# A change to a kernel

A Trainium2 kernel in Tile for eight cores. Each change is traced through the code before it is run; then its result is given, and at the end why.

## The inputs

From the reference program:

~~~python
D_MODEL = 1024
BATCH = 1
SEQ = 512
DEPTH = 2
N_EVEN = (DEPTH + 1) // 2
N_ODD = DEPTH // 2
ATTN_HEADS = 4
QK_DIM = 64
V_DIM = 2 * QK_DIM
ATTN_WIDTH = ATTN_HEADS * V_DIM
Q_BLOCK = 128
LRU_WIDTH = D_MODEL // 2
LRU_HEADS = 4
LRU_HEAD_DIM = LRU_WIDTH // LRU_HEADS
CONV_WIDTH = 4
LRU_C = 8.0
LRU_MIN_RAD = 0.9
LRU_MAX_RAD = 0.999
Q_COLS = ATTN_HEADS * 2 * QK_DIM
K_COLS = ATTN_HEADS * 2 * QK_DIM
V_COLS = ATTN_WIDTH
IN_COLS = Q_COLS + K_COLS + V_COLS + 2 * LRU_WIDTH
MIX_WIDTH = ATTN_WIDTH + LRU_WIDTH
FOURIER_GROUPS = 4
FOURIER_GROUP_DIM = D_MODEL // FOURIER_GROUPS
D_FF = -(-8 * D_MODEL // (3 * 256)) * 256
EPS = 1e-6
kernel_name = 'hybrid_diffattn_rglru_fnet_encoder'
_drawn_inputs = setup_float32
def setup_float32(seed: int = 0) -> dict:
    key = jax.random.key(0)
    ks = jax.random.split(key, 24)
    f32 = jnp.float32
    D = D_MODEL
    nrm = lambda k, shape, s: jax.random.normal(k, shape, f32) * s
    gain = lambda k, shape: 1.0 + 0.05 * jax.random.normal(k, shape, f32)
    rad2 = jax.random.uniform(ks[20], (N_EVEN, 2, LRU_WIDTH), f32,
                              LRU_MIN_RAD ** 2, LRU_MAX_RAD ** 2)
    a0 = jnp.sqrt(rad2)
    return {
        'x': jax.random.normal(ks[0], (BATCH, SEQ, D), f32),
        'ln_mix_pre': gain(ks[1], (DEPTH, D)),
        'ln_mix_post': gain(ks[2], (DEPTH, D)),
        'ln_ffn_pre': gain(ks[3], (DEPTH, D)),
        'ln_ffn_post': gain(ks[4], (DEPTH, D)),
        'w_in': nrm(ks[5], (N_EVEN, D, IN_COLS), D ** -0.5),
        'w_mix_out': nrm(ks[6], (N_EVEN, MIX_WIDTH, D), MIX_WIDTH ** -0.5),
        'lambda_q1': nrm(ks[7], (N_EVEN, QK_DIM), 0.1),
        'lambda_k1': nrm(ks[8], (N_EVEN, QK_DIM), 0.1),
        'lambda_q2': nrm(ks[9], (N_EVEN, QK_DIM), 0.1),
        'lambda_k2': nrm(ks[10], (N_EVEN, QK_DIM), 0.1),
        'attn_subln': gain(ks[11], (N_EVEN, V_DIM)),
        'conv_w': nrm(ks[12], (N_EVEN, CONV_WIDTH, LRU_WIDTH), CONV_WIDTH ** -0.5),
        'conv_b': nrm(ks[13], (N_EVEN, LRU_WIDTH), 0.01),
        'lru_w_a': nrm(ks[14], (N_EVEN, 2, LRU_HEADS, LRU_HEAD_DIM, LRU_HEAD_DIM), LRU_HEAD_DIM ** -0.5),
        'lru_b_a': nrm(ks[15], (N_EVEN, 2, LRU_WIDTH), 0.01),
        'lru_w_i': nrm(ks[16], (N_EVEN, 2, LRU_HEADS, LRU_HEAD_DIM, LRU_HEAD_DIM), LRU_HEAD_DIM ** -0.5),
        'lru_b_i': nrm(ks[17], (N_EVEN, 2, LRU_WIDTH), 0.01),
        'lru_lambda': jnp.log(a0) - jnp.log1p(-a0),
        'w_fourier_out': nrm(ks[18], (N_ODD, D, D), D ** -0.5),
        'w_ffn_gate': nrm(ks[19], (DEPTH, D, D_FF), D ** -0.5),
        'w_ffn_up': nrm(ks[21], (DEPTH, D, D_FF), D ** -0.5),
        'w_ffn_down': nrm(ks[22], (DEPTH, D_FF, D), D_FF ** -0.5),
    }
def setup_float32(seed=0):
    import zlib
    import numpy as np
    out = dict(_drawn_inputs(seed))
    spreads = {}
    factors = {'lambda_q2': 5.371,
     'lambda_k2': 26.618,
     'lru_b_a': 51.938,
     'lru_b_i': 31.575,
     'lambda_q1': 64.0,
     'lambda_k1': 64.0}
    for name, (base, spread) in spreads.items():
        noise = np.random.default_rng([zlib.crc32(name.encode()), seed]).standard_normal(out[name].shape)
        drawn = base * np.exp(spread * noise) if base else spread * noise
        out[name] = __import__('jax').numpy.asarray(drawn.astype(out[name].dtype))
    for name, factor in factors.items():
        out[name] = (out[name] * factor).astype(out[name].dtype)
    return out
def setup_inputs():
    return {k: jnp.asarray(v).astype(jnp.bfloat16) for k, v in setup_float32(0).items()}
~~~

## The kernel

This version passes the check below. Lines that stand in the diff are not repeated here, as marked.

~~~python
import numpy as np
import ml_dtypes
import concourse.bass as bass
from concourse import mybir
BF = mybir.dt.bfloat16
F32 = mybir.dt.float32
I16 = mybir.dt.int16
ACT = mybir.ActivationFunctionType
OP = mybir.AluOpType
GROUPS = [list(range(8))]
ALL = ("core_a", "core_b", "hbm")
def input_shard_spec():
    return {
        "w_ffn_gate": (None, None, ALL),
        "w_ffn_up": (None, None, ALL),
    }
def _bf(a):
    return np.ascontiguousarray(a).astype(ml_dtypes.bfloat16)
# ... lines 19 to 30 stand in the diff
    fd = np.zeros((128, 2, 2, 256))
    for c in range(2):
        fd[:, c, 0, :] = np.cos(ang)[128 * c : 128 * c + 128] / 16.0
        fd[:, c, 1, :] = -np.sin(ang)[128 * c : 128 * c + 128] / 16.0
    t["c_fd"] = _bf(fd)
    fs = np.zeros((8, 128, 4, 128))
    for c in range(8):
        s = 64 * c + np.arange(64)
        tt = 4 * p[:, None] + np.arange(4)[None, :]
        a = 2 * np.pi * ((tt[:, :, None] * s[None, None, :]) % 512) / 512.0
        fs[c, :, :, :64] = np.cos(a) / np.sqrt(512.0)
        fs[c, :, :, 64:] = np.sin(a) / np.sqrt(512.0)
    t["c_fs"] = _bf(fs)
    return t
def kernel(tc, ins, outs):
    nc = tc.nc
    with (
        tc.sbuf_pool(name="const", bufs=1) as cp,
        tc.sbuf_pool(name="wts", bufs=1) as wp,
        tc.sbuf_pool(name="work", bufs=1) as sp,
        tc.psum_pool(name="ps", bufs=1) as pp,
# ... lines 52 to 67 stand in the diff
        return nc.sync.dma_start(out=o, in_=i)
    def sload(o, i):
# ... lines 70 to 83 stand in the diff
    wv = wp.tile([128, 8, 128], BF, name="wv")
    wcol(wxr[:], head * 128 + 1536, 128)
# ... lines 86 to 99 stand in the diff
        sload(
            rows[37 + k : 38 + k, :].rearrange("o (d p) -> o d p", d=2),
# ... lines 102 to 107 stand in the diff
        src = ins[nm][0, :, :, :, :].rearrange("d h p c -> d (h p) c")
        sload(t[:], src[:, bass.ds(head * 128, 128), bass.ds(par * 64, 64)].rearrange("d p c -> p d c"))
    lam4 = cp.tile([128, 4, 64], BF, name="lam4")
    for k, nm in enumerate(("lambda_q1", "lambda_k1", "lambda_q2", "lambda_k2")):
        sload(lam4[:, k, :], ins[nm][0:1, :].to_broadcast([128, 64]))
    xres = sp.tile([128, 512], BF, name="xres")
    for h in range(2):
        sload(xres[64 * h : 64 * h + 64, :], x[0, bass.ds(pid * 64, 64), 512 * h : 512 * h + 512])
    gpost = {}
    for l in range(2):
        for nm in ("ln_mix_post", "ln_ffn_post"):
            t = cp.tile([128, 512], BF, name=f"{nm}{l}")
            for h in range(2):
# ... lines 121 to 134 stand in the diff
            src = ins[nm][l, :, :].rearrange("(k p) n -> p k n", p=128)
# ... lines 136 to 290 stand in the diff
            )
    v = sp.tile([128, 512], BF, name="v")
    def softmax_exp(i):
        pex[i] = sp.tile([128, 512], BF, name=f"pe{i}")
# ... lines 295 to 330 stand in the diff
    rrecv = sp.tile([128, 4, 64], BF, name="rrecv")
    def exchange(items):
        with tc.collective(replica_groups=GROUPS, shared_outs=[o for o, _, _ in items], sems=len(items)) as cc:
            sems = list(cc.sems)
            for (o, i, kw), rs in zip(items, sems):
                inc = cc.remote_dma_broadcast_einops(o, i, remote_sem=rs, **kw)
# ... lines 337 to 344 stand in the diff
    lv = cp.tile([128, 6], F32, name="lv")
    for k in range(2):
        ve.tensor_tensor_reduce(
# ... lines 348 to 362 stand in the diff
        ident[:, 0:64].unsqueeze(1).to_broadcast([128, 2, 64]),
        1.0,
        ident[:, 64:128].unsqueeze(1).to_broadcast([128, 2, 64]),
        OP.mult,
# ... lines 367 to 433 stand in the diff
            ve.tensor_tensor(
                snd[:].rearrange("p (j h) f -> p j h f", j=2),
                pt[:, 0:256].rearrange("p (j h f) -> p j h f", j=2, h=2),
                g.rearrange("p (h j) -> p j h", h=2)[:, 2 * c : 2 * c + 2, :].unsqueeze(3).to_broadcast([128, 2, 2, 64]),
                OP.mult,
            )
            r = sp.tile([128, 8, 4, 64], BF, name=f"rcv{l}{c}", tag=f"rcv{c}")
            rcv.append(r)
# ... lines 442 to 453 stand in the diff
                start=first,
                stop=last,
            )
        for b in range(4):
            for t in range(3):
                for kd in range(2):
                    mm(kd, t, 0, b, b == 0, False)
        hr, items = [], []
        for t in range(3):
# ... lines 463 to 469 stand in the diff
            ve.tensor_tensor(
                hs[0:m, :, :].rearrange("p s f -> p (s f)"), sg_[0:m, :], ps[1, t][0:m, :], OP.mult
            )
            r = sp.tile([128, 8, 64], BF, name=f"hr{l}{t}", tag=f"hr{t}")
            hr.append(r)
# ... lines 475 to 491 stand in the diff
    exchange(
        [
            (xg[h][:], hn[64 * h : 64 * h + 64, :], dict(repeat="R (p q) c -> S (R p) q c", sizes={"q": 4}))
# ... lines 495 to 516 stand in the diff
        else:
            act.activation(dst, psq[:], ACT.Copy)
    fT = sp.tile([128, 8, 64], BF, name="fT")
    for hf in range(2):
        psf = bank(2 + hf)
        for kk in range(4):
            k = 4 * hf + kk
            gq, e = k // 2, k % 2
            for n in range(4):
# ... lines 526 to 532 stand in the diff
                )
        dst = fT[:, 4 * hf : 4 * hf + 4, :].rearrange("p k c -> p (k c)")
        if hf == 0:
# ... lines 536 to 547 stand in the diff
        cs = slice(256 * c, 256 * c + 256)
        x4 = sp.tile([128, 256], BF, name=f"x4{c}")
        ve.scalar_tensor_tensor(x4[:], w[:, cs], r1, x3[:, cs], OP.mult, OP.add)
        o = sp.tile([128, 8, 256], BF, name=f"og{c}", tag=f"rcv{c}")
        og.append(o)
        items.append((o[:], x4[:], dict(repeat="R p c -> S p R c")))
    exchange(items)
    for c in range(2):
        for h in range(2):
            (nc.sync if h else nc.scalar).dma_start(
                out=out[0, :, 512 * h + 256 * c : 512 * h + 256 * c + 256].rearrange("(r p) c -> p r c", p=64),
                in_=og[c][64 * h : 64 * h + 64, :, :],
            )
~~~

## The check

Each version is built for the chip and then run in the instruction-level simulator with its race detector on. The run must end, and the outputs must be finite and agree with the reference within bounds. A version can fail by a data race, a semaphore race, a deadlock, NaN or inf, wrong values, a read of memory that it has not written, or a refusal by the build. The simulator fills memory that was never written with NaN and refuses most reads of bytes that still belong to an earlier tile. Tile gives a tile its slot at its first write; tiles of one tag take their slots in the order in which the code first writes them, while other ready work may be reordered; a deadlock over slots is found when the kernel is built.

## Change 1, to the kernel above

~~~diff
--- before.py
+++ after.py
@@ -19,12 +19,12 @@
 def _tables():
     p = np.arange(128)
     t = {}
-    per = np.zeros((8, 128, 257))
+    t["c_id"] = _bf(np.eye(128))
+    per = np.zeros((8, 128, 129))
     for c in range(8):
-        per[c, :, 0:128] = np.eye(128)
         for m in range(128):
-            per[c, 64 * (c % 2) + m % 64, 128 + m] = 1.0
-        per[c, :, 256] = 8.0 * 2.0 ** (-2.0 * (c // 2 + 1))
+            per[c, 64 * (c % 2) + m % 64, m] = 1.0
+        per[c, :, 128] = 8.0 * 2.0 ** (-2.0 * (c // 2 + 1))
     t["c_per"] = _bf(per)
     d = np.arange(256)
     ang = 2 * np.pi * ((d[:, None] * d[None, :]) % 256) / 256.0
@@ -52,16 +52,18 @@
         nc.allow_non_contiguous_dma(reason="small strided parameter loads"),
         nc.allow_low_precision(reason="bf16 activations"),
         tc.manual_schedule(
-            engines={mybir.EngineType.PE, mybir.EngineType.Activation, mybir.EngineType.SP}
+            engines={
+                mybir.EngineType.PE,
+                mybir.EngineType.Activation,
+                mybir.EngineType.SP,
+                mybir.EngineType.DVE,
+            }
         ),
     ):
         _emit(tc, nc, ins, outs[0], cp, wp, sp, pp)
 def _emit(tc, nc, ins, out, cp, wp, sp, pp):
     act, ve, pe, gp = nc.scalar, nc.vector, nc.tensor, nc.gpsimd
     tab = {k: nc.inline_tensor(v, name=k) for k, v in _tables().items()}
-    pid = nc.partition_id()
-    head = pid // 2
-    par = pid % 2
     def bank(k, dt=F32):
         return pp.tile([128, 512] if dt == F32 else [128, 1024], dt, name=f"bk{k}", tag=f"bk{k}")
     def load(o, i):
@@ -70,14 +72,52 @@
         return nc.gpsimd.dma_start(out=o, in_=i)
     def table(name):
         act.preload_act_table_set(name)
+    def after(later, earlier):
+        tc.add_manual_dep(
+            later.ins,
+            earlier.ins.name,
+            mybir.DependencyInfo(mybir.DependencyClass.Sync, mybir.DependencyReason.DATA),
+        )
     NLE, EXPS, SILU = "natural_log_exp_and_others", "exp_and_others", "silu_and_others"
     x = ins["x"]
     w_in = ins["w_in"]
-    xin = sp.tile([128, 4, 1024], BF, name="xin", tag="A8")
+    xin = [sp.tile([128, 1024], BF, name=f"xin{i}", tag=f"A{i}") for i in range(4)]
     for i in range(4):
-        load(xin[:, i, :], x[0, 128 * i : 128 * i + 128, :])
+        load(xin[i][:], x[0, 128 * i : 128 * i + 128, :])
+    ident = cp.tile([128, 128], BF, name="ident")
+    act.dma_start(out=ident[:], in_=tab["c_id"][:, :])
+    ident = ident[:]
+    rows0 = cp.tile([16, 128], BF, name="rows0")
+    act.dma_start(out=rows0[:], in_=ins["ln_mix_pre"][:, :].rearrange("l (c p) -> (l c) p", p=128))
+    table(NLE)
+    it = sp.tile([128, 896], mybir.dt.int32, name="it", tag="pT")
+    gp.iota(it[:], pattern=[[-1, 896]], base=384, channel_multiplier=1)
+    wz = cp.tile([128, 512], BF, name="wz")
+    ve.memset(wz[:], 0.0)
+    rows = cp.tile([64, 128], BF, name="rows")
+    ve.memset(rows[:], 0.0)
+    eps = cp.tile([128, 1], F32, name="eps")
+    ve.memset(eps[:], 1e-6)
+    onesf = cp.tile([128, 128], F32, name="onesf")
+    ve.memset(onesf[:], 1.0)
+    ones = cp.tile([128, 128], BF, name="ones")
+    ve.memset(ones[:], 1.0 / 128.0)
+    tiny = cp.tile([128, 1], F32, name="tiny")
+    ve.memset(tiny[:], 5.5e-20)
+    xr = sp.tile([128, 516], BF, name="xr")
+    ve.memset(xr[:], 0.0)
+    def warm(n, rhs=None, k=7):
+        ps = bank(k)
+        for _ in range(n):
+            if rhs is None:
+                pe.matmul(ps[:], wz[:, 0:128], wz[:], start=True, stop=True)
+            else:
+                pe.matmul(ps[:, 0 : rhs.shape[-1]], wz[:, 0:128], rhs, start=True, stop=True)
+    pid = nc.partition_id()
+    head = pid // 2
+    par = pid % 2
     def wcol(t, start, n):
-        load(t, w_in[0, :, bass.ds(start, n)].rearrange("(k p) n -> p k n", p=128))
+        return load(t, w_in[0, :, bass.ds(start, n)].rearrange("(k p) n -> p k n", p=128))
     wxr = wp.tile([128, 8, 128], BF, name="wxr")
     wqk = wp.tile([128, 8, 128], BF, name="wqk")
     wyg = wp.tile([128, 8, 64], BF, name="wyg")
@@ -86,14 +126,8 @@
     wcol(wqk[:, :, 0:64], pid * 64, 64)
     wcol(wqk[:, :, 64:128], pid * 64 + 512, 64)
     wcol(wyg[:], pid * 64 + 2048, 64)
-    wcol(wv[:], head * 128 + 1024, 128)
-    per = cp.tile([128, 257], BF, name="per")
-    sload(per[:], tab["c_per"][bass.ds(pid, 1), :, :].rearrange("o p c -> (o p) c"))
-    ident, sel = per[:, 0:128], per[:, 128:256]
-    rows = cp.tile([64, 128], BF, name="rows")
-    ve.memset(rows[:], 0.0)
-    sload(rows[0:16, :], ins["ln_mix_pre"][:, :].rearrange("l (c p) -> (l c) p", p=128))
-    sload(rows[16:32, :], ins["ln_ffn_pre"][:, :].rearrange("l (c p) -> (l c) p", p=128))
+    last_mix = wcol(wv[:], head * 128 + 1024, 128)
+    per = cp.tile([128, 129], BF, name="per")
     sload(rows[32:36, :], ins["conv_w"][0, :, bass.ds(head * 128, 128)])
     sload(rows[36:37, :], ins["conv_b"][0:1, bass.ds(head * 128, 128)])
     for k, nm in enumerate(("lru_b_a", "lru_b_i", "lru_lambda")):
@@ -102,6 +136,9 @@
             ins[nm][0:1, :, bass.ds(pid * 64, 64)],
         )
     sload(rows[40:41, :], ins["attn_subln"][0:1, :])
+    sload(rows[16:32, :], ins["ln_ffn_pre"][:, :].rearrange("l (c p) -> (l c) p", p=128))
+    sload(per[:], tab["c_per"][bass.ds(pid, 1), :, :].rearrange("o p c -> (o p) c"))
+    sel = per[:, 0:128]
     wa = wp.tile([128, 2, 64], BF, name="wa")
     wi = wp.tile([128, 2, 64], BF, name="wi")
     for t, nm in ((wa, "lru_w_a"), (wi, "lru_w_i")):
@@ -121,14 +158,14 @@
                 sload(t[64 * h : 64 * h + 64, :], ins[nm][l : l + 1, 512 * h : 512 * h + 512].to_broadcast([64, 512]))
             gpost[nm, l] = t
     wmo = {}
-    for h in range(4):
-        wmo[h] = wp.tile([128, 1024], BF, name=f"wmo{h}", tag=f"wmo{h}")
-        load(wmo[h][:], ins["w_mix_out"][0, 128 * h : 128 * h + 128, :])
     src = ins["w_mix_out"][0, 512:1024, :].rearrange("(p q) c -> p q c", q=4)
     for q in range(4):
         wmo[4 + q] = wp.tile([128, 1024], BF, name=f"wmo{4 + q}", tag=f"wmo{4 + q}")
         load(wmo[4 + q][:], src[:, q, :])
-    wg, wu, wd = {}, {}, {}
+    for h in range(4):
+        wmo[h] = wp.tile([128, 1024], BF, name=f"wmo{h}", tag=f"wmo{h}")
+        load(wmo[h][:], ins["w_mix_out"][0, 128 * h : 128 * h + 128, :])
+    wg, wu, wd = {}, {}, {0: {}, 1: {}}
     def load_gu(l):
         for nm, dct in (("w_ffn_gate", wg), ("w_ffn_up", wu)):
             t = wp.tile([128, 8, 352], BF, name=f"{nm}{l}")
@@ -136,155 +173,167 @@
             for hf in range(2):
                 load(t[:, 4 * hf : 4 * hf + 4, :], src[:, 4 * hf : 4 * hf + 4, :])
             dct[l] = t
-    def load_down(l):
-        wd[l] = {}
-        for t in range(3):
+    CH = [(t, r) for t in range(3) for r in range(8)]
+    def load_down(l, chunks, tag=None, dep=None):
+        for n, (t, r) in enumerate(chunks):
             m = 128 if t < 2 else 96
-            for r in range(8):
-                w = wp.tile([128, 1024], BF, name=f"wd{l}_{t}_{r}", tag=f"wd{t}_{r}")
-                load(w[0:m, :], ins["w_ffn_down"][l, 352 * r + 128 * t : 352 * r + 128 * t + m, :])
-                wd[l][t, r] = w
+            tg = tag[n] if tag else f"wd{t}_{r}"
+            pool = sp if tg[0] in "AC" else wp
+            w = pool.tile([128, 1024], BF, name=f"wd{l}_{t}_{r}", tag=tg)
+            ld = load(w[0:m, :], ins["w_ffn_down"][l, 352 * r + 128 * t : 352 * r + 128 * t + m, :])
+            if dep is not None:
+                after(ld, dep)
+            wd[l][t, r] = w
     load_gu(0)
-    load_down(0)
-    fs = wp.tile([128, 4, 128], BF, name="fs")
-    load(fs[:], tab["c_fs"][bass.ds(pid, 1), :, :, :].rearrange("o p q c -> (o p) q c"))
-    fd = wp.tile([128, 2, 2, 256], BF, name="fd")
-    load(fd[:], tab["c_fd"][:, :, :, :])
-    load_gu(1)
-    table(NLE)
-    eps = cp.tile([128, 1], F32, name="eps")
-    ve.memset(eps[:], 1e-6)
-    ones = cp.tile([128, 128], BF, name="ones")
-    ve.memset(ones[:], 1.0 / 128.0)
-    it = sp.tile([128, 1024], mybir.dt.int32, name="it", tag="pT")[:, 0:896]
-    gp.iota(it, pattern=[[-1, 896]], base=384, channel_multiplier=1)
+    load_down(0, CH[:5])
     def rsqrt(o, v, scale=1.0, bias=None):
         act.activation(o, v, ACT.Ln, bias=eps[:] if bias is None else bias, scale=scale)
-        act.activation(o, o, ACT.Exp, scale=-0.5)
-    hnT = sp.tile([128, 8, 512], BF, name="hnT", tag="C8")
-    xs = sp.tile([128, 4, 1024], BF, name="xs", tag="B8")
+        return act.activation(o, o, ACT.Exp, scale=-0.5)
+    hnT = [sp.tile([128, 8, 256], BF, name=f"hnT{h}", tag=f"C{h}") for h in range(2)]
     jka = sp.tile([128, 512], BF, name="jka")
     jkd = sp.tile([128, 512], BF, name="jkd")
     ssq = sp.tile([128, 2, 4], F32, name="ssq")
     r0 = sp.tile([128, 4], F32, name="r0")
-    pts = [bank(k, BF) for k in range(4)]
+    pts = [[bank(2 * h + c, BF) for c in range(2)] for h in range(2)]
+    bias = cp.tile([128, 896], F32, name="bias")
+    ve.scalar_tensor_tensor(bias[:], it[:], -1.0, it[:], OP.mult, OP.min)
+    warm(8)
+    def stats(i):
+        act.activation(jka[:], xin[i][:, 0:512], ACT.Square, accum_out=ssq[:, 0, i : i + 1])
+        ve.tensor_tensor_reduce(
+            jkd[:], xin[i][:, 512:1024], xin[i][:, 512:1024], 1.0, 0.0, OP.mult, OP.add, ssq[:, 1, i : i + 1]
+        )
+    def tpose(i):
+        for k in range(8):
+            o = 256 * (k % 4) + 128 * (i % 2)
+            pe.transpose(pts[i // 2][k // 4][:, o : o + 128], xin[i][:, 128 * k : 128 * k + 128], ident)
+    cols0 = cp.tile([128, 16], F32, name="cols0")
+    gmix = [cols0[:, 0:8], cols0[:, 8:16]]
+    def evac(h):
+        for k in range(4):
+            act.activation(
+                hnT[h][:, k, :], pts[h][0][:, 256 * k : 256 * k + 256], ACT.Copy, scale=gmix[0][:, k : k + 1]
+            )
+        ve.tensor_tensor(
+            hnT[h][:, 4:8, :],
+            pts[h][1][:].rearrange("p (k t) -> p k t", k=4),
+            gmix[0][:, 4:8].unsqueeze(2).to_broadcast([128, 4, 256]),
+            OP.mult,
+        )
+    stats(0)
+    tpose(0)
+    pc = bank(7, BF)
+    pe.transpose(pc[:, 0:16], rows0[:], ident[0:16, 0:16])
+    ve.tensor_copy(cols0[:], pc[:, 0:16])
+    stats(1)
+    tpose(1)
+    evac(0)
+    tpose(2)
+    stats(2)
+    tpose(3)
+    evac(1)
+    stats(3)
+    ve.tensor_tensor(ssq[:, 0, :], ssq[:, 0, :], ssq[:, 1, :], OP.add)
+    rsqrt(r0[:], ssq[:, 0, :], 1.0 / 1024.0)
+    dg = sp.tile([128, 4, 128], F32, name="dg", tag="s0")
     for i in range(4):
-        act.activation(jka[:], xin[:, i, 0:512], ACT.Square, accum_out=ssq[:, 0, i : i + 1])
-        ve.tensor_tensor_reduce(
-            jkd[:], xin[:, i, 512:1024], xin[:, i, 512:1024], 1.0, 0.0, OP.mult, OP.add, ssq[:, 1, i : i + 1]
-        )
-        ve.tensor_tensor(ssq[:, 0, i : i + 1], ssq[:, 0, i : i + 1], ssq[:, 1, i : i + 1], OP.add)
-        rsqrt(r0[:, i : i + 1], ssq[:, 0, i : i + 1], 1.0 / 1024.0)
-        ve.tensor_scalar(xs[:, i, :], xin[:, i, :], r0[:, i : i + 1], None, OP.mult)
+        ve.tensor_scalar(dg[:, i, :], ident, r0[:, i : i + 1], None, OP.mult)
+    def proj(w, m, ps, h):
         for k in range(8):
-            pe.transpose(
-                pts[k // 2][:, 512 * (k % 2) + 128 * i : 512 * (k % 2) + 128 * i + 128],
-                xs[:, i, 128 * k : 128 * k + 128],
-                ident,
-            )
-    pc = bank(4, BF)
+            pe.matmul(ps[0:m, 256 * h : 256 * h + 256], w[:, k, :], hnT[h][:, k, :], start=(k == 0), stop=(k == 7))
+    ps_xr, ps_qk = bank(4), bank(5)
+    proj(wxr, 128, ps_xr, 0)
+    proj(wqk, 128, ps_qk, 0)
+    proj(wxr, 128, ps_xr, 1)
+    ps_b = bank(7)
+    pe.matmul(ps_b[:], onesf[:], dg[:].rearrange("p a b -> p (a b)"), start=True, stop=True)
+    rB = sp.tile([128, 512], F32, name="rB", tag="s1")
+    act.activation(rB[:], ps_b[:], ACT.Copy)
+    pc = bank(0, BF)
     pe.transpose(pc[:, 0:64], rows[:], ident[0:64, 0:64])
     cols = cp.tile([128, 64], F32, name="cols")
     ve.tensor_copy(cols[:], pc[:, 0:64])
-    gmix = [cols[:, 0:8], cols[:, 8:16]]
     gffn = [cols[:, 16:24], cols[:, 24:32]]
     cwf, cbf, lf, subg = cols[:, 32:36], cols[:, 36:37], cols[:, 37:40], cols[:, 40:41]
-    for k in range(8):
-        src = pts[k // 2][:, 512 * (k % 2) : 512 * (k % 2) + 512]
-        if k % 3 == 0:
-            act.activation(hnT[:, k, :], src, ACT.Copy, scale=gmix[0][:, k : k + 1])
-        else:
-            ve.tensor_scalar(hnT[:, k, :], src, gmix[0][:, k : k + 1], None, OP.mult)
+    diag = cp.tile([128, 4, 128], BF, name="diag")
+    for jj in range(4):
+        ve.tensor_scalar(diag[:, jj, :], ident, cwf[:, jj : jj + 1], None, OP.mult)
+    ve.tensor_tensor(xr[:, 2:514], ps_xr[:], rB[:], OP.mult)
+    proj(wqk, 128, ps_qk, 1)
     hb = cp.tile([128, 2], F32, name="hb")
-    ve.tensor_scalar(hb[:], lf[:, 0:2], 0.5, None, OP.mult)
     la = cp.tile([128, 4], F32, name="la")
     ls4 = cp.tile([128, 2], F32, name="ls4")
+    ve.tensor_scalar(hb[:], lf[:, 0:2], 0.5, None, OP.mult)
     ve.tensor_scalar(la[:, 0:1], lf[:, 2:3], 0.0, None, OP.min)
     ve.scalar_tensor_tensor(la[:, 1:2], la[:, 0:1], 2.0, lf[:, 2:3], OP.mult, OP.subtract)
     act.activation(la[:, 1:2], la[:, 1:2], ACT.Exp)
     act.activation(la[:, 1:2], la[:, 1:2], ACT.Ln, bias=1.0)
+    table(EXPS)
+    kT = sp.tile([64, 512], BF, name="kT")
+    qT = sp.tile([64, 512], BF, name="qT")
+    ve.tensor_tensor(kT[:], ps_qk[64:128, :], rB[64:128, :], OP.mult)
+    ve.tensor_tensor(qT[:], ps_qk[0:64, :], rB[0:64, :], OP.mult)
     ve.tensor_sub(ls4[:, 0:1], la[:, 0:1], la[:, 1:2])
     ve.tensor_scalar(ls4[:, 1:2], ls4[:, 0:1], -4.0, None, OP.mult)
     ve.tensor_scalar(ls4[:, 0:1], ls4[:, 0:1], 4.0, None, OP.mult)
-    table(EXPS)
-    diag = cp.tile([128, 4, 128], BF, name="diag")
-    for jj in range(4):
-        ve.tensor_scalar(diag[:, jj, :], ident, cwf[:, jj : jj + 1], None, OP.mult)
-    def proj(w, m, bk):
-        ps = bank(bk)
-        for k in range(8):
-            pe.matmul(ps[0:m, :], w[:, k, :], hnT[:, k, :], start=(k == 0), stop=(k == 7))
-        return ps
-    ps_xr = proj(wxr, 128, 4)
-    xr = sp.tile([128, 516], BF, name="xr")
-    ve.memset(xr[:], 0.0)
-    ve.tensor_copy(xr[:, 2:514], ps_xr[:])
-    ps_qk = proj(wqk, 128, 5)
-    qT = sp.tile([64, 512], BF, name="qT")
-    kT = sp.tile([64, 512], BF, name="kT")
+    slope = cp.tile([128, 1], F32, name="slope")
+    ve.tensor_copy(slope[:], per[:, 128:129])
+    ve.tensor_scalar(bias[:], bias[:], slope[:, 0:1], None, OP.mult)
     ps_c = bank(6)
     for jj in range(4):
         pe.matmul(ps_c[:], diag[:, jj, :], xr[:, jj : jj + 512], start=(jj == 0), stop=(jj == 3))
     xc = sp.tile([128, 512], BF, name="xc")
-    act.activation(qT[:], ps_qk[0:64, :], ACT.Copy)
     act.activation(xc[:], ps_c[:], ACT.Identity, bias=cbf)
-    ve.tensor_copy(kT[:], ps_qk[64:128, :])
-    ps_yg = proj(wyg, 64, 0)
+    mx = sp.tile([128, 4], F32, name="mx")
+    sm = sp.tile([128, 4], F32, name="sm")
+    pn, pex, s = {}, {}, {}
+    def score(i):
+        ps_s = bank(i)
+        pe.matmul(ps_s[:], qT[:, 128 * i : 128 * i + 128], kT[:], start=True, stop=True)
+        s[i] = sp.tile([128, 512], F32, name=f"s{i}", tag=f"s{i}")
+        ve.tensor_tensor_reduce(
+            s[i][:], ps_s[:], bias[:, 384 - 128 * i : 896 - 128 * i], 1.0, -3.0e38, OP.add, OP.max, mx[:, i : i + 1]
+        )
+        ve.tensor_scalar(mx[:, i : i + 1], mx[:, i : i + 1], -0.125, None, OP.mult)
     def gate(w0, w1, bk):
         ps = bank(bk)
         pe.matmul(ps[0:64, :], w0, xc[:], start=True, stop=True)
         pe.matmul(ps[64:128, :], w1, xc[:, ::-1], start=True, stop=True)
         return ps
-    ps_r = gate(wa[:, 0, :], wa[:, 1, :], 1)
-    ps_i = gate(wi[:, 0, :], wi[:, 1, :], 2)
-    ps_x2 = gate(sel[:, 0:64], sel[:, 64:128], 3)
+    score(0)
+    score(1)
+    ps_r = gate(wa[:, 0, :], wa[:, 1, :], 4)
+    ps_i = gate(wi[:, 0, :], wi[:, 1, :], 5)
+    ps_x2 = gate(sel[:, 0:64], sel[:, 64:128], 6)
     tr = sp.tile([128, 512], F32, name="tr")
     ti = sp.tile([128, 512], F32, name="ti")
     av = sp.tile([128, 512], F32, name="av")
     th = sp.tile([128, 512], F32, name="th")
     a2 = sp.tile([128, 512], F32, name="a2")
+    y = sp.tile([64, 512], F32, name="y")
     y2 = sp.tile([64, 512], F32, name="y2")
     gl = sp.tile([64, 512], F32, name="gl")
     C = [slice(0, 256), slice(256, 512)]
-    act.activation(y2[:], ps_yg[0:64, :], ACT.Square)
-    for c in C:
-        act.activation(tr[:, c], ps_r[:, c], ACT.Tanh, bias=hb[:, 0:1], scale=0.5)
-    for c in C:
-        act.activation(th[:, c], tr[:, c], ACT.Tanh, bias=ls4[:, 1:2], scale=ls4[:, 1:2])
+    act.activation(tr[:], ps_r[:], ACT.Tanh, bias=hb[:, 0:1], scale=0.5)
+    act.activation(av[:], tr[:], ACT.Exp, bias=ls4[:, 0:1], scale=ls4[:, 0:1])
+    act.activation(th[:], tr[:], ACT.Tanh, bias=ls4[:, 1:2], scale=ls4[:, 1:2])
     act.activation(ti[:], ps_i[:], ACT.Tanh, bias=hb[:, 1:2], scale=0.5)
+    score(2)
+    ps_yg = bank(7)
+    proj(wyg, 64, ps_yg, 0)
+    proj(wyg, 64, ps_yg, 1)
+    ve.tensor_tensor(a2[:], av[:], av[:], OP.mult)
+    score(3)
+    ve.tensor_tensor(y[:], ps_yg[0:64, :], rB[0:64, :], OP.mult)
+    act.activation(y2[:], y[:], ACT.Square)
+    ve.scalar_tensor_tensor(th[:], a2[:], 1.0, th[:], OP.add, OP.mult)
     gp.tensor_scalar(y2[:], y2[:], 0.044715, 1.0, OP.mult, OP.add)
-    ve.tensor_tensor(y2[:], y2[:], ps_yg[0:64, :], OP.mult)
-    act.activation(y2[:], y2[:], ACT.Tanh, scale=0.7978845608028654)
-    ve.scalar_tensor_tensor(gl[:], y2[:], 1.0, ps_yg[0:64, :], OP.add, OP.mult)
-    table(NLE)
-    for c in C:
-        act.activation(av[:, c], tr[:, c], ACT.Exp, bias=ls4[:, 0:1], scale=ls4[:, 0:1])
-    for c in C:
-        ve.tensor_tensor(a2[:, c], av[:, c], av[:, c], OP.mult)
-        ve.scalar_tensor_tensor(th[:, c], a2[:, c], 1.0, th[:, c], OP.add, OP.mult)
-    ve.scalar_tensor_tensor(ti[:], ti[:], 1.0, ps_x2[:], OP.add, OP.mult)
-    bias = cp.tile([128, 896], F32, name="bias")
-    slope = cp.tile([128, 1], F32, name="slope")
-    ve.tensor_copy(slope[:], per[:, 256:257])
-    ve.tensor_scalar(bias[:], it, slope[:, 0:1], None, OP.mult)
-    ve.scalar_tensor_tensor(bias[:], bias[:], -1.0, bias[:], OP.mult, OP.min)
-    mx = sp.tile([128, 4], F32, name="mx")
-    sm = sp.tile([128, 4], F32, name="sm")
-    pn, pex, s = {}, {}, {}
-    for i in range(4):
-        ps_s = bank((4, 5, 6, 4)[i])
-        pe.matmul(ps_s[:], qT[:, 128 * i : 128 * i + 128], kT[:], start=True, stop=True)
-        s[i] = sp.tile([128, 512], F32, name=f"s{i}")
-        ve.tensor_tensor_reduce(
-            s[i][:], ps_s[:], bias[:, 384 - 128 * i : 896 - 128 * i], 1.0, -3.0e38, OP.add, OP.max, mx[:, i : i + 1]
-        )
-        ve.tensor_scalar(mx[:, i : i + 1], mx[:, i : i + 1], -0.125, None, OP.mult)
-    ps_v = bank(5)
+    ps_v = bank(0)
     for i in range(4):
         for k in range(8):
             pe.matmul(
                 ps_v[:, 128 * i : 128 * i + 128],
-                hnT[:, k, 128 * i : 128 * i + 128],
+                hnT[i // 2][:, k, 128 * (i % 2) : 128 * (i % 2) + 128],
                 wv[:, k, :],
                 start=(k == 0),
                 stop=(k == 7),
@@ -295,36 +344,60 @@
         act.activation(
             pex[i][:], s[i][:], ACT.Exp, bias=mx[:, i : i + 1], scale=0.125, accum_out=sm[:, i : i + 1]
         )
+    def softmax_norm(i):
         ve.reciprocal(sm[:, i : i + 1], sm[:, i : i + 1])
         pn[i] = sp.tile([128, 512], BF, name=f"pn{i}")
         ve.tensor_scalar(pn[i][:], pex[i][:], sm[:, i : i + 1], None, OP.mult)
+    pT = sp.tile([128, 4, 512], BF, name="pT", tag="pT")
+    def p_trans(i):
+        pt = bank((1, 2, 3, 4)[i], BF)
+        for kc in range(4):
+            pe.transpose(pt[:, 128 * kc : 128 * kc + 128], pn[i][:, 128 * kc : 128 * kc + 128], ident)
+        return pt
+    def p_evac(i, pt):
+        ve.tensor_copy(pT[:, :, 128 * i : 128 * i + 128], pt[:, 0:512].rearrange("p (k q) -> p k q", k=4))
     softmax_exp(0)
-    act.activation(v[:], ps_v[:], ACT.Copy)
+    ve.tensor_tensor(y2[:], y2[:], y[:], OP.mult)
+    act.activation(y2[:], y2[:], ACT.Tanh, scale=0.7978845608028654)
+    table(NLE)
+    ve.scalar_tensor_tensor(ti[:], ti[:], 1.0, ps_x2[:], OP.add, OP.mult)
+    softmax_norm(0)
+    pt0 = p_trans(0)
+    ve.scalar_tensor_tensor(gl[:], y2[:], 1.0, y[:], OP.add, OP.mult)
+    sq = sp.tile([128, 512], F32, name="sq", tag="a2")
+    hh = sp.tile([128, 512], F32, name="hh", tag="tr")
+    for n, c in enumerate(C):
+        act.activation(sq[:, c], th[:, c], ACT.Ln, scale=0.25, bias=tiny[:])
+        act.activation(sq[:, c], sq[:, c], ACT.Exp, scale=0.5)
     softmax_exp(1)
-    LN_FLOOR = 5.5e-20
-    sq = sp.tile([128, 512], F32, name="sq", tag="a2")
-    for c in C:
-        ve.tensor_scalar(th[:, c], th[:, c], 0.25, LN_FLOOR, OP.mult, OP.max)
-        act.activation(sq[:, c], th[:, c], ACT.Ln)
-        act.activation(sq[:, c], sq[:, c], ACT.Exp, scale=0.5)
+    softmax_exp(2)
+    softmax_exp(3)
+    p_evac(0, pt0)
+    for n, c in enumerate(C):
         ve.tensor_tensor(sq[:, c], sq[:, c], ti[:, c], OP.mult)
-    hh = sp.tile([128, 512], F32, name="hh", tag="tr")
-    ve.tensor_tensor_scan(hh[:], av[:], sq[:], 0.0, OP.mult, OP.add)
+        ve.tensor_tensor_scan(
+            hh[:, c], av[:, c], sq[:, c], 0.0 if n == 0 else hh[:, 255:256], OP.mult, OP.add
+        )
+    softmax_norm(1)
+    pt1 = p_trans(1)
+    for i in range(4):
+        act.activation(v[:, 128 * i : 128 * i + 128], ps_v[:, 128 * i : 128 * i + 128], ACT.Copy, scale=r0[:, i : i + 1])
     hs_ = sp.tile([64, 512], F32, name="hs_", tag="ti")
     ve.tensor_tensor(hs_[:], hh[0:64, :], hh[64:128, ::-1], OP.add)
+    softmax_norm(2)
+    pt2 = p_trans(2)
     rsend = sp.tile([64, 8, 64], BF, name="rsend")
     ve.scalar_tensor_tensor(rsend[:].rearrange("p s f -> p (s f)"), hs_[:], 0.5, gl[:], OP.mult, OP.mult)
-    softmax_exp(2)
-    softmax_exp(3)
-    pT = sp.tile([128, 4, 512], BF, name="pT")
+    softmax_norm(3)
+    pt3 = p_trans(3)
+    p_evac(1, pt1)
+    p_evac(2, pt2)
+    p_evac(3, pt3)
+    ps_o = bank(5)
     for i in range(4):
-        pt = bank((4, 6, 0, 1)[i], BF)
+        q = slice(128 * i, 128 * i + 128)
         for kc in range(4):
-            pe.transpose(pt[:, 128 * kc : 128 * kc + 128], pn[i][:, 128 * kc : 128 * kc + 128], ident)
-        ve.tensor_copy(pT[:, :, 128 * i : 128 * i + 128], pt[:, 0:512].rearrange("p (k q) -> p k q", k=4))
-    ps_o = bank(2)
-    for kc in range(4):
-        pe.matmul(ps_o[:], v[:, 128 * kc : 128 * kc + 128], pT[:, kc, :], start=(kc == 0), stop=(kc == 3))
+            pe.matmul(ps_o[:, q], v[:, 128 * kc : 128 * kc + 128], pT[:, kc, q], start=(kc == 0), stop=(kc == 3))
     osend = sp.tile([128, 8, 64], BF, name="osend")
     act.activation(osend[:].rearrange("p s f -> p (s f)"), ps_o[:], ACT.Copy)
     orecv = sp.tile([128, 8, 64], BF, name="orecv")
@@ -337,8 +410,8 @@
                 cc.wait_inc(rs, inc, acquire=[o])
     exchange(
         [
+            (rrecv[:], rsend[:], dict(rearrange="R (p q) S f -> S (R p) q f", sizes={"q": 4})),
             (orecv[:], osend[:], dict(rearrange="R p S f -> S p R f")),
-            (rrecv[:], rsend[:], dict(rearrange="R (p q) S f -> S (R p) q f", sizes={"q": 4})),
         ]
     )
     lt = cp.tile([128, 64], F32, name="lt")
@@ -348,15 +421,6 @@
             lt[:], lam4[:, 2 * k, :], lam4[:, 2 * k + 1, :], 1.0, 0.0, OP.mult, OP.add, lv[:, k : k + 1]
         )
     act.activation(lv[:, 0:2], lv[:, 0:2], ACT.Exp)
-    ve.scalar_tensor_tensor(lv[:, 2:3], lv[:, 0:1], 0.2, lv[:, 1:2], OP.add, OP.subtract)
-    ve.tensor_scalar(lv[:, 3:4], lv[:, 2:3], -1.0, None, OP.mult)
-    ve.tensor_tensor(lv[:, 3:4], lv[:, 3:4], lv[:, 2:3], OP.max)
-    ve.tensor_scalar(lv[:, 3:4], lv[:, 3:4], 1.0, None, OP.max)
-    ve.reciprocal(lv[:, 3:4], lv[:, 3:4])
-    ve.scalar_tensor_tensor(lv[:, 4:5], lv[:, 2:3], -1.0, lv[:, 3:4], OP.mult, OP.mult)
-    ve.scalar_tensor_tensor(lv[:, 5:6], lv[:, 3:4], 1e-6, lv[:, 3:4], OP.mult, OP.mult)
-    sg = cp.tile([128, 1], F32, name="sg")
-    ve.tensor_scalar(sg[:], subg, 0.8, None, OP.mult)
     pair = cp.tile([128, 128], F32, name="pair")
     ve.scalar_tensor_tensor(
         pair[:].rearrange("p (a b) -> p a b", a=2),
@@ -367,67 +431,89 @@
         OP.add,
     )
     ve.tensor_scalar(pair[:], pair[:], 1.0 / 1024.0, None, OP.mult)
+    sg = cp.tile([128, 1], F32, name="sg")
+    ve.tensor_scalar(sg[:], subg, 0.8, None, OP.mult)
+    ve.scalar_tensor_tensor(lv[:, 2:3], lv[:, 0:1], 0.2, lv[:, 1:2], OP.add, OP.subtract)
+    ve.tensor_scalar(lv[:, 3:4], lv[:, 2:3], -1.0, None, OP.mult)
+    ve.tensor_tensor(lv[:, 3:4], lv[:, 3:4], lv[:, 2:3], OP.max)
+    ve.tensor_scalar(lv[:, 3:4], lv[:, 3:4], 1.0, None, OP.max)
+    ve.reciprocal(lv[:, 3:4], lv[:, 3:4])
+    ve.scalar_tensor_tensor(lv[:, 4:5], lv[:, 2:3], -1.0, lv[:, 3:4], OP.mult, OP.mult)
+    ve.scalar_tensor_tensor(lv[:, 5:6], lv[:, 3:4], 1e-6, lv[:, 3:4], OP.mult, OP.mult)
+    S0 = sp.tile([128, 1], F32, name="S0")
+    act.activation(jka[:], xres[:], ACT.Square, accum_out=S0[:])
+    ps_0 = bank(6)
+    pe.matmul(ps_0[:, 0:1], pair[:], S0[:], start=True, stop=True)
+    s2 = sp.tile([128, 1], F32, name="s2_in")
+    ve.tensor_copy(s2[:], ps_0[:, 0:1])
+    def coltile(ps, lhsT, w, first, last):
+        for c in range(2):
+            for h in range(2):
+                pe.matmul(
+                    ps[c][64 * h : 64 * h + 64, 0:256],
+                    lhsT,
+                    w[:, 512 * h + 256 * c : 512 * h + 256 * c + 256],
+                    start=first,
+                    stop=last,
+                )
+    ps_m = [bank(4), bank(5)]
+    warm(8)
+    for k in range(4):
+        coltile(ps_m, rrecv[:, k, :], wmo[4 + k], k == 0, False)
     od = sp.tile([128, 4, 64], F32, name="od")
     ov = orecv[:].rearrange("p (h m) f -> p h m f", m=2)
-    ve.tensor_scalar(od[:], ov[:, :, 1, :], lv[:, 4:5], None, OP.mult)
+    od0 = ve.tensor_scalar(od[:], ov[:, :, 1, :], lv[:, 4:5], None, OP.mult)
     ve.scalar_tensor_tensor(od[:], ov[:, :, 0, :], lv[:, 3:4], od[:], OP.mult, OP.add)
+    load_down(0, CH[5:14], dep=od0)
     osq = sp.tile([128, 256], BF, name="osq")
     act.activation(osq[:], od[:].rearrange("p h f -> p (h f)"), ACT.Square)
     ps_n = bank(3)
     pe.matmul(ps_n[:, 0:256], ones[:], osq[:], start=True, stop=True)
+    warm(3, osq[:])
     orr = sp.tile([128, 256], F32, name="orr")
     rsqrt(orr[:], ps_n[:, 0:256], bias=lv[:, 5:6])
     on = sp.tile([128, 256], BF, name="on")
     ve.scalar_tensor_tensor(on[:], od[:].rearrange("p h f -> p (h f)"), sg[:], orr[:], OP.mult, OP.mult)
-    def coltile(ps, lhsT, w, first, last):
-        pe.matmul(ps[0:64, :], lhsT, w[:, 0:512], start=first, stop=last)
-        pe.matmul(ps[64:128, :], lhsT, w[:, 512:1024], start=first, stop=last)
-    ps_m = bank(4)
     for k in range(4):
-        coltile(ps_m, on[:, 64 * k : 64 * k + 64], wmo[k], k == 0, False)
-    for k in range(4):
-        coltile(ps_m, rrecv[:, k, :], wmo[4 + k], False, k == 3)
-    wf = []
-    for k in range(8):
-        t = wp.tile([128, 1024], BF, name=f"wf{k}", tag=f"wmo{k}")
-        load(t[:], ins["w_fourier_out"][0, 128 * k : 128 * k + 128, :])
-        wf.append(t)
-    load_down(1)
-    def sumsq(src, o):
-        act.activation(jka[:], src, ACT.Square, accum_out=o)
-    def row_phase(ps, g, xold, s0, name, bk, last=False):
+        coltile(ps_m, on[:, 64 * k : 64 * k + 64], wmo[k], False, k == 3)
+    def row_phase(ps, g, xold, s2, name, last=False):
+        H = [slice(0, 256), slice(256, 512)]
         S = sp.tile([128, 4], F32, name="S_" + name)
-        sumsq(ps[:], S[:, 0:1])
         w = sp.tile([128, 512], F32, name="w_row", tag="s3")
-        ve.tensor_tensor(w[:], ps[:], g[:], OP.mult)
-        psr = bank(bk)
+        act.activation(jka[:, 0:256], ps[1][:, 0:256], ACT.Square, accum_out=S[:, 1:2])
+        ve.tensor_tensor(w[:, H[0]], ps[0][:, 0:256], g[:, H[0]], OP.mult)
+        act.activation(jka[:, 0:256], ps[0][:, 0:256], ACT.Square, accum_out=S[:, 0:1])
+        ve.tensor_tensor(w[:, H[1]], ps[1][:, 0:256], g[:, H[1]], OP.mult)
+        psr, psq = bank(3), bank(7)
         sc = sp.tile([128, 8], F32, name="sc_" + name)
-        n = 1
-        if not last:
-            ve.tensor_copy(S[:, 3:4], s0)
-            ve.tensor_tensor_reduce(jkd[:], w[:], xold[:], 2.0, 0.0, OP.mult, OP.add, S[:, 1:2])
-            sumsq(w[:], S[:, 2:3])
-            n = 4
-        pe.matmul(psr[:, 0:n], pair[:], S[:, 0:n], start=True, stop=True)
         r1 = sc[:, 0:1]
+        pe.matmul(psr[:, 0:1], pair[:], S[:, 0:1], start=True, stop=False)
+        pe.matmul(psr[:, 0:1], pair[:], S[:, 1:2], start=False, stop=True)
+        if last:
+            rsqrt(r1, psr[:, 0:1])
+            return w, r1
+        act.activation(jka[:], w[:], ACT.Square, accum_out=S[:, 3:4])
+        ve.tensor_tensor_reduce(jkd[:], w[:], xold[:], 2.0, 0.0, OP.mult, OP.add, S[:, 2:3])
+        warm(4, wz[:], k=6)
+        pe.matmul(psq[:, 0:2], pair[:], S[:, 2:4], start=True, stop=True)
+        warm(5, jkd[:], k=6)
         rsqrt(r1, psr[:, 0:1])
-        if last:
-            return w, r1
-        ve.tensor_copy(sc[:, 4:7], psr[:, 1:4])
+        ve.tensor_copy(sc[:, 4:6], psq[:, 0:2])
         ve.scalar_tensor_tensor(sc[:, 1:2], sc[:, 5:6], r1, sc[:, 4:5], OP.mult, OP.add)
-        ve.scalar_tensor_tensor(sc[:, 2:3], sc[:, 1:2], r1, sc[:, 6:7], OP.mult, OP.add)
+        ve.scalar_tensor_tensor(sc[:, 2:3], sc[:, 1:2], r1, s2, OP.mult, OP.add)
         rsqrt(sc[:, 3:4], sc[:, 2:3])
         xn = sp.tile([128, 512], F32, name="xn_" + name, tag={"m0": "xnA", "f0": "xnB", "m1": "xnA"}[name])
-        ve.scalar_tensor_tensor(xn[:], w[:], r1, xold[:], OP.mult, OP.add)
-        return xn, sc[:, 3:4]
-    def ffn(l, xn, r2, bk_t):
+        for h in H:
+            ve.scalar_tensor_tensor(xn[:, h], w[:, h], r1, xold[:, h], OP.mult, OP.add)
+        return xn, sc[:, 3:4], sc[:, 2:3]
+    def ffn(l, xn, r2, hook):
         g = gffn[l]
         hn = sp.tile([128, 512], BF, name=f"hnf{l}", tag="hn")
         rcv, items = [], []
         for c in range(2):
             cs = slice(256 * c, 256 * c + 256)
             ve.tensor_scalar(hn[:, cs], xn[:, cs], r2, None, OP.mult)
-            pt = bank(bk_t[c], BF)
+            pt = bank(c, BF)
             for j in range(2):
                 pe.transpose(pt[:, 128 * j : 128 * j + 128], hn[:, 256 * c + 128 * j : 256 * c + 128 * j + 128], ident)
             snd = sp.tile([128, 4, 64], BF, name=f"snd{l}{c}", tag=f"snd{c}")
@@ -442,12 +528,13 @@
             items.append((r[:], snd[:], dict(repeat="R p k f -> S p R k f")))
         exchange(items)
         table(SILU)
+        warm(8, hn[:], k=6)
         ps = {(kd, t): bank(2 * t + kd) for t in range(3) for kd in range(2)}
         M = (128, 128, 96)
         W = (wg[l], wu[l])
         def mm(kd, t, c, b, first, last):
             k = 4 * (b % 2) + 2 * c + b // 2
-            pe.matmul(
+            return pe.matmul(
                 ps[kd, t][0 : M[t], :],
                 W[kd][:, k, 128 * t : 128 * t + M[t]],
                 rcv[c][:, :, b, :],
@@ -463,7 +550,9 @@
             m = M[t]
             for kd in range(2):
                 for b in range(4):
-                    mm(kd, t, 1, b, False, b == 3)
+                    i = mm(kd, t, 1, b, False, b == 3)
+                    if t == kd == b == 0:
+                        hook(i)
             sg_ = sp.tile([128, 512], F32, name=f"sg{l}{t}", tag=f"s{t}")
             act.activation(sg_[0:m, :], ps[0, t][0:m, :], ACT.Silu)
             hs = sp.tile([128, 8, 64], BF, name=f"hs{l}{t}", tag=f"hs{t}")
@@ -475,17 +564,33 @@
             items.append((r[0:m, :, :], hs[0:m, :, :], dict(rearrange="R p S f -> S p R f")))
         exchange(items)
         table(NLE)
-        pd = bank(6)
+        pd = [bank(6), bank(7)]
         for t in range(3):
             for r in range(8):
                 coltile(pd, hr[t][0 : M[t], r, :], wd[l][t, r][0 : M[t], :], t == 0 and r == 0, t == 2 and r == 7)
         return pd
-    S0 = sp.tile([128, 4], F32, name="S0")
-    sumsq(xres[:], S0[:, 0:1])
-    x1, r2 = row_phase(ps_m, gpost["ln_mix_post", 0], xres, S0[:, 0:1], "m0", 5)
-    pd = ffn(0, x1, r2, (0, 1))
-    sumsq(x1[:], S0[:, 1:2])
-    x2, r2 = row_phase(pd, gpost["ln_ffn_post", 0], x1, S0[:, 1:2], "f0", 5)
+    wf = []
+    fs = wp.tile([128, 4, 128], BF, name="fs")
+    fd = wp.tile([128, 2, 2, 256], BF, name="fd")
+    def hook0(i):
+        load_down(0, CH[14:], dep=i)
+        load(fs[:], tab["c_fs"][bass.ds(pid, 1), :, :, :].rearrange("o p q c -> (o p) q c"))
+        load(fd[:], tab["c_fd"][:, :, :, :])
+        for k in range(8):
+            t = wp.tile([128, 1024], BF, name=f"wf{k}", tag=f"wmo{k}")
+            load(t[:], ins["w_fourier_out"][0, 128 * k : 128 * k + 128, :])
+            wf.append(t)
+        load_gu(1)
+        load_down(1, CH[:4], tag=["A0", "A1", "A2", "A3"])
+    def hook1(i):
+        pass
+    x1, r2, s2 = row_phase(ps_m, gpost["ln_mix_post", 0], xres, s2, "m0")
+    pd = ffn(0, x1, r2, hook0)
+    fdg = [sp.tile([128, 4, 2, 256], BF, name=f"fdg{h}", tag=f"C{h}") for h in range(2)]
+    for k in range(8):
+        ve.tensor_scalar(fdg[k // 4][:, k % 4, :, :], fd[:, k % 2, :, :], gmix[1][:, k : k + 1], None, OP.mult)
+    load_down(1, CH[4:12])
+    x2, r2, s2 = row_phase(pd, gpost["ln_ffn_post", 0], x1, s2, "f0")
     hn = sp.tile([128, 512], BF, name="hnm", tag="hn")
     ve.tensor_scalar(hn[:], x2[:], r2, None, OP.mult)
     xg = [sp.tile([128, 4, 512], BF, name=f"xg{h}", tag=f"rcv{h}") for h in range(2)]
@@ -495,22 +600,21 @@
             for h in range(2)
         ]
     )
-    sumsq(x2[:], S0[:, 2:3])
-    fdg = sp.tile([128, 8, 2, 256], BF, name="fdg", tag="B8")
-    for k in range(8):
-        ve.tensor_scalar(fdg[:, k, :, :], fd[:, k % 2, :, :], gmix[1][:, k : k + 1], None, OP.mult)
+    warm(8, hn[:])
     pqT = sp.tile([128, 8, 128], BF, name="pqT")
     for h in range(2):
         psq = bank(h)
         for j in range(4):
             for q in range(4):
-                pe.matmul(
+                i = pe.matmul(
                     psq[:, 128 * j : 128 * j + 128],
                     xg[h][:, q, 128 * j : 128 * j + 128],
                     fs[:, q, :],
                     start=(q == 0),
                     stop=(q == 3),
                 )
+                if h == 1 and j == 0 and q == 0:
+                    load_down(1, CH[12:], dep=i)
         dst = pqT[:, 4 * h : 4 * h + 4, :].rearrange("p k c -> p (k c)")
         if h == 0:
             ve.tensor_copy(dst, psq[:])
@@ -526,7 +630,7 @@
                 c, cs = n // 2, n % 2
                 pe.matmul(
                     psf[:, 64 * kk : 64 * kk + 64],
-                    fdg[:, 2 * gq + c, cs, 128 * e : 128 * e + 128],
+                    fdg[gq // 2][:, 2 * (gq % 2) + c, cs, 128 * e : 128 * e + 128],
                     pqT[:, 2 * gq + c, 64 * cs : 64 * cs + 64],
                     start=(n == 0),
                     stop=(n == 3),
@@ -536,12 +640,12 @@
             ve.tensor_copy(dst, psf[:, 0:256])
         else:
             act.activation(dst, psf[:, 0:256], ACT.Copy)
-    ps_f = bank(4)
+    ps_f = [bank(4), bank(5)]
     for k in range(8):
         coltile(ps_f, fT[:, k, :], wf[k], k == 0, k == 7)
-    x3, r2 = row_phase(ps_f, gpost["ln_mix_post", 1], x2, S0[:, 2:3], "m1", 5)
-    pd = ffn(1, x3, r2, (0, 1))
-    w, r1 = row_phase(pd, gpost["ln_ffn_post", 1], x3, None, "f1", 5, last=True)
+    x3, r2, s2 = row_phase(ps_f, gpost["ln_mix_post", 1], x2, s2, "m1")
+    pd = ffn(1, x3, r2, hook1)
+    w, r1 = row_phase(pd, gpost["ln_ffn_post", 1], x3, None, "f1", last=True)
     items = []
     og = []
     for c in range(2):
~~~

### Trace

1. Hunks in diff order.
 - Tables: `c_id` split from `c_per`, which shrinks from 257 to 129 columns.
 - Schedule: DVE joins the `manual_schedule` engines.
 - Front: `xin` becomes four tiles, tags A0..A3; `ident`, `rows0`, `it` (tag pT), `wz`, `onesf`, `tiny`, `xr`; `warm` writes bank 7 or 6.
 - Parameters: `per` is loaded later; `rows[0:16]` is no longer loaded.
 - Weights: `load_down` takes chunks, tags and a dependency.
 - Norm and projections: `hnT` halves (tags C0, C1), `dg` (tag s0), `rB` (tag s1), raw x transposed, `1/rms` applied after projection.
 - Attention and LRU: scores in banks 0..3, gates in 4..6, `ps_yg` in 7, softmax interleaved with the scan.
 - Exchange order is swapped; `coltile` takes two banks; `row_phase` uses banks 3 and 7; `ffn` takes a hook.
 - Fourier: `fdg` halves on C0, C1; `wd` for layer 1 on A0..A3 and wd tags.

2. Tables and rows. `per[:, 0:128]` is `sel` and `per[:, 128:129]` is the slope, matching the new indices m and 128. `ident` comes from `c_id` by its own DMA. `rows` gets a full memset first; columns 0 to 15 of `cols` become zeros, but `gmix` now reads `cols0`, written from `rows0` [16,128] through a transpose with `ident[0:16, 0:16]`. Names and bytes agree.

3. Front banks. `pts` takes banks 0..3 as BF [128,1024]. `o = 256*(k%4) + 128*(i%2)`: for i=0, k=0 the offset is 0; for i=3, k=7 it is 896, ending at 1024. `evac(0)` follows `tpose(0)` and `tpose(1)`, so bank 0 and 1 contents are whole. Bank 7 passes from `warm(8)` to `pc` to `ps_b`, each read before the next PE write is due.

4. Does the split projection destroy a group in a shared bank? `proj(wxr,128,ps_xr,0)` finishes columns 0..255 with k=7 before `proj(wxr,128,ps_xr,1)` starts columns 256..511. By the Trainium skill's PSUM page `first_mm` clears bits and not data, so the finished half survives.

5. `dg` on tag s0. It is written by four `ve.tensor_scalar`, read by the `ps_b` matmul only, and that matmul precedes `score(0)`. The first write of `s[0]` comes on DVE in `score(0)`; its wait is on a PE instruction that needs nothing later from DVE. The slot turns over.

6. `rB` on tag s1. Written by `act.activation(rB[:], ps_b[:], ACT.Copy)`. The pool is `tc.sbuf_pool(name="work", bufs=1)`, so tag s1 has one slot. Readers in code order:
 - `ve.tensor_tensor(xr[:, 2:514], ps_xr[:], rB[:], OP.mult)`
 - `ve.tensor_tensor(kT[:], ps_qk[64:128, :], rB[64:128, :], OP.mult)`
 - `ve.tensor_tensor(qT[:], ps_qk[0:64, :], rB[0:64, :], OP.mult)`
 - `ve.tensor_tensor(y[:], ps_yg[0:64, :], rB[0:64, :], OP.mult)`, which stands after `score(3)`.

7. Is another tile of tag s1 first written before that last reader? `score(i)` has `s[i] = sp.tile([128, 512], F32, name=f"s{i}", tag=f"s{i}")` and then a `ve.tensor_tensor_reduce(s[i][:], ...)`. For i=0 the tag is s0. For i=1 it is s1, the tag of `rB`. The call order is `score(0)`, `score(1)`, the gates, `score(2)`, both `proj(wyg...)`, the `a2` product, `score(3)`, then the `y` product. So `s[1]` asks for the slot while `rB` still has a reader to come.

8. Could DVE issue the `y` product first? The diff adds `mybir.EngineType.DVE` to `manual_schedule`, which keeps DVE in code order. The reduce of `score(1)` heads the queue and waits for the release of `rB`; that release depends on all accessors of `rB`, including the `y` product queued behind it on the same engine. The `y` product also needs `ps_yg`, whose PE matmuls come after the matmul of `score(2)`, but the DVE self-cycle suffices. No second slot exists with `bufs=1`, and both tiles are 2048 bytes of the same pool `sp`. The cycle is closed on every schedule.

9. Remaining tags. `it` on pT is last read by the `bias` instruction long before `p_evac(0)`. `sq` on a2 follows the `th` product that reads `a2`; `hh` on tr follows the two activations reading `tr`; `hs_` on ti follows the `sq` products. `xin` on A0..A3 is finished before `hook0` loads `wd` there, and `hnT` is finished before `fdg`. None repeats the pattern of step 7.

10. Later banks. `row_phase` of `pd` reads bank 7 as `ps[1]` for S and for w before `psq = bank(7)` is written, and bank 6 as `ps[0]` before `warm(4, ..., k=6)`. Both reads are earlier in code and do not need `psq`. `ps_m` in banks 4 and 5 holds groups on partitions 0..63 and 64..127, hence different quadrants, so each `start` leaves the other group alone.

11. `load_down` dependencies. `CH[5:14]` waits for `od0`, and `CH[14:]` for a gate matmul of `ffn(0)` that uses only `wg`. The printed matmuls that read these chunks come later, so no cycle shows. The lines inside `exchange` that issue and wait are partly left out.

12. Weighing. One fault is certain: the single slot of s1 is wanted by `s[1]` in `score(1)` while the `y` product, behind it in the fixed DVE order, still needs `rB`. The slot wait keeps the old data from being overwritten, so this would not show as wrong values or a stale read. The forecast is a deadlock over slots, found when the kernel is built, before anything runs.

Verdict before the run: it deadlocks (chance of passing: 3 in 100).

### Result

The version deadlocked.

~~~text
concourse.bass_interp.DeadlockException: Deadlock detected!
Tile s1_384 (needed by I-385, InstCustomDveAnt from kernel.py::294) is waiting for a slot of tag 's1' (without tag= or offset=, a tile's tag is its name) of pool 'work' (bufs=1); all of that tag's slots are held by rB_329.
If the tiles on a line above must be live at the same time, raise bufs= for their tag or give some of them another tag.
Core 0, ins I-386, InstTensorScalarPtr from kernel.py::297 deadlocked waiting for instruction I-385, InstCustomDveAnt from kernel.py::294 to complete in instruction I-386
Core 0, ins I-411, InstCustomDveAnt from kernel.py::294 deadlocked waiting for instruction I-386, InstTensorScalarPtr from kernel.py::297 to start in instruction I-411
Core 0, ins I-412, InstTensorScalarPtr from kernel.py::297 deadlocked waiting for instruction I-411, InstCustomDveAnt from kernel.py::294 to complete in instruction I-412
Core 0, ins I-430, InstTensorTensor from kernel.py::325 deadlocked waiting for instruction I-412, InstTensorScalarPtr from kernel.py::297 to start in instruction I-430
Core 0, ins I-434, InstCustomDveAnt from kernel.py::294 deadlocked waiting for instruction I-430, InstTensorTensor from kernel.py::325 to start in instruction I-434
Core 0, ins I-436, InstTensorTensor from kernel.py::327 deadlocked waiting for instruction I-435, InstTensorScalarPtr from kernel.py::297 to start in instruction I-436
Core 0, ins I-437, InstActivation from kernel.py::328 deadlocked waiting for instruction I-436, InstTensorTensor from kernel.py::327 to complete in instruction I-437
Core 0, ins I-438, InstTensorScalarPtr from kernel.py::329 deadlocked waiting for instruction I-430, InstTensorTensor from kernel.py::325 to complete in instruction I-438
Core 0, ins I-438, InstTensorScalarPtr from kernels/ti
~~~

## Trying a fix

Steps 6 to 8 found this fault. The message names it: `s1_384`, wanted by I-385 at line 294 in `score(1)`, waits on `rB_329`, which holds tag `s1` of pool `work` (bufs=1). The `y` product is queued behind it on DVE. `rB` needs a tag first rewritten after that product; `xnA` costs nothing.

~~~diff
--- before.py
+++ after.py
@@ -248,5 +248,5 @@
     ps_b = bank(7)
     pe.matmul(ps_b[:], onesf[:], dg[:].rearrange("p a b -> p (a b)"), start=True, stop=True)
-    rB = sp.tile([128, 512], F32, name="rB", tag="s1")
+    rB = sp.tile([128, 512], F32, name="rB", tag="xnA")
     act.activation(rB[:], ps_b[:], ACT.Copy)
     pc = bank(0, BF)
~~~

The next tile of `xnA` is `xn_m0`, [128, 512] F32 in the same pool, first written in `row_phase` long after the `y` product, so the slot turns over and `s[1]` finds `s1` free. The space total is unchanged. `dg` on `s0` is read before `score(0)` and can stay. What remains is a second fault that the deadlock hid, such as wrong values or a race in the many other hunks; none shows in the printed lines. Chance of passing: 85 in 100.

The patched version passed the check.

The run confirms that `rB` on `xnA` ends the deadlock and that no second fault stood behind it in the check; the patched version was not run on a chip. The patch cures the fault: it adds no tile slot and undoes no part of the change. The first write of `xn_m0` now follows the `y` product, which the fixed DVE order puts first anyway. `dg` stays on `s0`, and this run passes with it there.

## Why change 1 failed

The rule that decides the case comes from the code and the message: here the pool with `bufs=1` has one slot per tag, and a tile gives its slot up only after its last access, read or write. On an engine kept in code order, that reader must not stand behind the next tile's first write.

Before the change there was no `rB`, each `s[i]` took the same tag `s{i}` from its name, and DVE was not in `manual_schedule`.

On a chip. The build stops while the instructions are being ordered, so no program exists and nothing reaches a chip.

The trace in hindsight. The forecast was right, and steps 6 to 8 decided it. Step 5's conclusion on `s0` holds too: the patched version passes with `dg` still on that tag.

Step 3's "each read before the next PE write is due" is wrong for bank 7's first holder: `warm(8)` writes it and no printed line reads it.

Step 11 is wrong to say that lines inside `exchange` are left out: its body is printed in the kernel up to the `inc =` line, and its last line, `cc.wait_inc(rs, inc, acquire=[o])`, stands in the diff. The gate matmul that step 11 names reads `rcv[1]` besides `wg`; `wg` is only its one weight tile.

To carry over. When a change gives a new tile an existing tag in a bufs=1 pool and also fixes an engine's order, find the tile's last reader and check that it stands before the next tile's first write on that engine.
